# A change to a kernel

A Trainium2 kernel in raw Bass. Each change is traced through the code before it is run; then its result is given, and at the end why.

## The inputs

From the reference program:

~~~python
D_MODEL = 1024
BATCH = 1
SEQ = 512
DEPTH = 1
DEC_BATCH = 8
DEC_SEQ = 1
PAST_LEN = 256
PAGE_SIZE = 128
MIX_WIDTH = D_MODEL
SB_WIDTH = MIX_WIDTH // 2
SSM_WIDTH = MIX_WIDTH - SB_WIDTH
SB_HEAD_DIM = 64
SB_HEADS = SB_WIDTH // SB_HEAD_DIM
SB_BIAS_LO = -7.0
SB_BIAS_HI = -4.0
SSM_GROUP = 16
SSM_GROUPS = SSM_WIDTH // SSM_GROUP
SSM_STATE = 64
IN_WIDTH = 3 * SB_WIDTH + SSM_WIDTH
MEM_TOKENS = 256
MEM_HEADS = 4
MEM_HEAD_DIM = D_MODEL // MEM_HEADS
D_FF = ((8 * D_MODEL // 3 + 127) // 128) * 128
CONV_W = 3
BLOCK_Q = 128
EPS = 1e-6
DT_MIN = 1e-3
DT_MAX = 1e-1
kernel_name = "hymba_s5_stickbreaking_memxattn_convffn_step"
~~~

The reference program's inputs, by name, type and shape:

~~~text
x_prompt: float32 [1, 512, 1024]
x_sample: float32 [8, 1, 1024]
cache_sb_k: float32 [1, 20, 128, 8, 64]
cache_sb_v: float32 [1, 20, 128, 8, 64]
page_table: int32 [8, 2]
state_ssm_re: float32 [1, 8, 32, 64]
state_ssm_im: float32 [1, 8, 32, 64]
state_conv: float32 [1, 8, 2, 2816]
cache_mem_k: float32 [1, 8, 256, 4, 256]
cache_mem_v: float32 [1, 8, 256, 4, 256]
mem_prompt: float32 [1, 256, 1024]
g_mix: float32 [1, 1024]
w_in: float32 [1, 1024, 2048]
sb_bias: float32 [1, 8]
lam_re: float32 [1, 32, 64]
lam_im: float32 [1, 32, 64]
log_dt: float32 [1, 32]
b_re: float32 [1, 32, 64, 16]
b_im: float32 [1, 32, 64, 16]
c_re: float32 [1, 32, 16, 64]
c_im: float32 [1, 32, 16, 64]
d_skip: float32 [1, 512]
w_glu: float32 [1, 512, 512]
b_glu: float32 [1, 512]
g_sb_out: float32 [1, 512]
g_ssm_out: float32 [1, 512]
w_out: float32 [1, 1024, 1024]
g_mem_q: float32 [1, 1024]
g_mem_kv: float32 [1, 1024]
w_mq: float32 [1, 1024, 1024]
w_mk: float32 [1, 1024, 1024]
w_mv: float32 [1, 1024, 1024]
w_mo: float32 [1, 1024, 1024]
g_ffn: float32 [1, 1024]
w_gate: float32 [1, 1024, 2816]
w_up: float32 [1, 1024, 2816]
conv_w: float32 [1, 3, 2816]
conv_b: float32 [1, 2816]
w_down: float32 [1, 2816, 1024]
g_final: float32 [1024]
~~~

## The kernel

This version passes the check below. Parts that the changes do not touch are left out, as marked.

~~~python
from contextlib import ExitStack, contextmanager
import numpy as np
import concourse.bass as bass
from concourse import mybir
F32 = mybir.dt.float32
F32R = mybir.dt.float32r
I32 = mybir.dt.int32
ALU = mybir.AluOpType
ACT = mybir.ActivationFunctionType
AX = mybir.AxisListType
P = 128
D = 1024
KT = D // P
TP = 512
NS = 8
T = TP + NS
HALF = T // 2
EPS = 1e-6
SBW = 512
AT = SBW // P
HEADS = 8
DH = 64
PAGES = 2
PAIRS = 16
GP = 32
CH = 4
NCH = TP // CH
MT = 256
MH = 4
LANE = 32
FF = 2816
FT = FF // P
DOWN_CHUNKS = (8, 8, 6)
N_U, N_Q, N_K, N_V, N_GLU, N_MK, N_MV, N_OUT, N_MQ, N_MO, N_GU, N_DOWN, N_END = (
# ... lines 35 to 39 left out
COL = {}
# ... lines 41 to 44 left out
NCOL = _at
TWO_PI_INV = float(np.float32(1.0 / (2.0 * np.pi)))
ROUND = 12582912.0
TWO_PI_A = 6.28125
TWO_PI_B = 0.0019350051879882812
TWO_PI_C = float(2.0 * np.pi - 6.28125 - 0.0019350051879882812)
HALF_PI = float(np.pi / 2)
PI_IN = 3.1415925
class Order:
    def __init__(self, eng, sem):
        self.eng, self.sem, self.count = eng, sem, 0
    def done(self, ins):
        ins.then_inc(self.sem, 1)
        self.count = self.count + 1
        self.eng.wait_ge(self.sem, self.count)
    @contextmanager
    def loop(self, turns, per_turn):
        start = self.count
        with self.eng.Fori(0, turns) as i:
            self.count = i * per_turn + start
            yield i
        self.count = start + turns * per_turn
def build(nc, xT, memT, wblk, cols_d, bc_d, dskip_d, consts_d, pages_d, kpool, vpool, kmem, vmem,
          conv_prev_rows,
          y_out, k_out, v_out, vs_out, ssm_out_d, gate_out, conv_s0_out, mk_out, mv_out):
    ctx = ExitStack()
    s5ctx, midctx, xctx, ffctx, sbctx = (ExitStack() for _ in range(5))
    def sem(name):
        return ctx.enter_context(nc.semaphore(name))
    def sbuf(where, name, shape, dt=F32):
        return where.enter_context(nc.sbuf_tensor(name, shape, dt))
    with ctx:
        w_raw = sbuf(ctx, "w_raw", [P, 4, 1024])
        w_hi = sbuf(ctx, "w_hi", [P, 2, 1024], F32R)
        w_lo = sbuf(ctx, "w_lo", [P, 2, 1024], F32R)
        x = sbuf(ctx, "x", [P, KT, T])
        h_hi = sbuf(ctx, "h_hi", [P, KT, T], F32R)
        h_lo = sbuf(ctx, "h_lo", [P, KT, T], F32R)
        consts = sbuf(ctx, "consts", [P, 4, P])
        ident, ntri, nones, ones = (consts[:, i, :] for i in range(4))
        cols = sbuf(ctx, "cols", [P, NCOL])
        rinv = sbuf(ctx, "rinv", [P, T])
        rinv_col = sbuf(ctx, "rinv_col", [P, 5])
        acc = sbuf(ctx, "acc", [P, T])
        sq = sbuf(ctx, "sq", [P, T])
        cap = sbuf(ctx, "cap", [P, HEADS])
        never = sbuf(ctx, "never", [P, P])
        hmask = sbuf(ctx, "hmask", [P, HEADS])
        sel = sbuf(ctx, "sel", [P, 4, 4])
        page_ids = sbuf(ctx, "page_ids", [1, NS * PAGES], I32)
        ssm_out = sbuf(ctx, "ssm_out", [P, 2, PAIRS, NS + 1])
        qT = sbuf(sbctx, "qT", [P, AT, T])
        kT = sbuf(sbctx, "kT", [P, AT, T])
        vtok = sbuf(sbctx, "vtok", [P, 4, SBW])
        w2re = sbuf(s5ctx, "w2re", [P, PAIRS, P])
        w2im = sbuf(s5ctx, "w2im", [P, PAIRS, P])
        qre = sbuf(s5ctx, "qre", [P, PAIRS, CH, GP])
        qim = sbuf(s5ctx, "qim", [P, PAIRS, CH, GP])
        mt = sbuf(s5ctx, "mt", [P, PAIRS, P])
# ... lines 104 to 113 left out
        s5ctx.close()
        bmat = ere[:, :, :].rearrange("p k c -> p (k c)")[:, 0:1024].rearrange(
            "p (a k g) -> p a k g", a=2, k=PAIRS)
        ncim = ere[:, :, :].rearrange("p k c -> p (k c)")[:, 1024:1536].rearrange("p (k g) -> p k g", k=PAIRS)
        dskip = ere[:, :, :].rearrange("p k c -> p (k c)")[:, 1536:2048].rearrange("p (k g) -> p k g", k=PAIRS)
        wtre = sre[:, 0:PAIRS * P].rearrange("p (k j g) -> p k j g", k=PAIRS, j=CH)
        wtim = sim[:, 0:PAIRS * P].rearrange("p (k j g) -> p k j g", k=PAIRS, j=CH)
        sre3 = sre[:, :].rearrange("p (k c) -> p k c", k=PAIRS)
        sim3 = sim[:, :].rearrange("p (k c) -> p k c", k=PAIRS)
        uT = kT
        vs = w2re[0:NS, 0:4, :].rearrange("p k s -> p (k s)")
        tmp = vtok
        mkT = sbuf(midctx, "mkT", [P, KT, MT])
        mv = sbuf(midctx, "mv", [P, 2, D])
        memx = mv[:, :, :].rearrange("p a (b t) -> p (a b) t", t=MT)
        att = ExitStack()
        sp = sbuf(att, "sp", [P, 2, 1536])
        osb = sbuf(att, "osb", [P, AT, T])
        yT = sbuf(att, "yT", [P, AT, T])
        m_hi = sbuf(att, "m_hi", [P, KT, MT], F32R)
        m_lo = sbuf(att, "m_lo", [P, KT, MT], F32R)
        kpg = sbuf(att, "kpg", [P, 4, SBW])
        vpg = sbuf(att, "vpg", [P, 4, SBW])
        qdz = sbuf(att, "qdz", [P, AT, NS * LANE])
        dq = sbuf(att, "dq", [P, PAGES * P])
        az = sbuf(att, "az", [P, PAGES, NS, LANE])
        dz = sbuf(att, "dz", [P, 4, PAGES * NS * HEADS])
        rinv_m = sbuf(att, "rinv_m", [P, MT])
        att.close()
# ... lines 143 to 163 left out
        pj = ctx.enter_context(nc.psum_tensor("pj", [P, 4, 512], F32))
        aux = ctx.enter_context(nc.psum_tensor("aux", [P, 4, 512], F32))
# ... lines 166 to 168 left out
        consts_loaded = sem("consts_loaded")
# ... lines 170 to 211 left out
        vs_done = sem("vs_done")
        vs_read = sem("vs_read")
        states_done = sem("states_done")
        ssm_out_done = sem("ssm_out_done")
        y_done = sem("y_done")
        gelu_done = sem("gelu_done")
        y_hi_done = sem("y_hi_done")
        y_split = sem("y_split")
        qk_done = sem("qk_done")
        capped = sem("capped")
        soft_log = sem("soft_log")
        soft_done = sem("soft_done")
        never_built = sem("never_built")
        cum_done = sem("cum_done")
        a_exp = sem("a_exp")
        av_done = sem("av_done")
        o_read = sem("o_read")
        qdz_ready = sem("qdz_ready")
        masks_ready = sem("masks_ready")
        dq_copied = sem("dq_copied")
        dq_turned = sem("dq_turned")
        az_cleared = sem("az_cleared")
        dmask_ready = sem("dmask_ready")
        dx_done = sem("dx_done")
        dscore_pg = sem("dscore_pg")
# ... lines 237 to 278 left out
        def col(name, i=0, n=1):
            return cols[:, COL[name] + i:COL[name] + i + n]
        def h0(part, k):
            return col("h0_im" if part else "h0_re", NS * k, NS)
        def halves(ap):
            return ap.rearrange("p (a t) -> p a t", a=2)
        def slot(e):
            return pj[:, 2 * (e % 2):2 * (e % 2) + 2, 0:HALF]
        def raw_count(n, i=0, step=4):
            return 16 * (n // 4 + 1) + i * (16 * step // 4)
        REGION = [(0, 0, 512), (1, 128, 512), (2, 256, 512), (1, 0, 128)]
        sps = [sp[:, 0, :], sp[:, 1, :], mkT[:, :, :].rearrange("p k t -> p (k t)")[:, 0:1536]]
        def at(h, i, q0):
            bank, a, b = REGION[i]
            t = aux if h % 2 == 0 else pj
            return t[:, bank, a + q0 - 128 * i:b]
        def sp_at(h, i, q0):
            bank, a, b = REGION[i]
            return sps[h % 3][:, 512 * bank + a + q0 - 128 * i:512 * bank + b]
        def spans(h):
            t = aux if h % 2 == 0 else pj
            flat = t[:, :, :].rearrange("p b c -> p (b c)")
            return [(flat[:, a:b], sps[h % 3][:, a:b]) for a, b in ((0, 1024), (1280, 1536))]
        def page_of(m):
            c, t, s = m // 8, m // 4 % 2, m % 4
            return PAGES * (4 * c + s) + t
        def value_slot(m):
            return (vpg if m // 4 % 2 == 0 else kpg)[:, m % 4, :]
        def o_bank(pair):
            return (aux if pair % 2 == 0 else pj)[:, 3, :]
        block = ctx.enter_context(nc.Block())
        @block.sync
        def _(sp_eng):
            eng = sp_eng
            def load_block(n):
                if n >= 4:
                    eng.wait_ge(lo_done, n - 3)
                eng.dma_start(w_raw[:, n % 4, :], wblk[n]).then_inc(raw_loaded[n % 4], 16)
            def load_blocks(first, last):
                with eng.Fori(0, (last - first) // 4) as i:
                    for s in range(4):
                        eng.wait_ge(lo_done, first + s - 3 + i * 4)
                        eng.dma_start(w_raw[:, (first + s) % 4, :], wblk[i * 4 + (first + s)]).then_inc(
                            raw_loaded[(first + s) % 4], 16)
# ... lines 323 to 328 left out
            eng.dma_start(dskip[96:128], dskip_d).then_inc(s5_loaded, 16)
            eng.dma_start(consts[:, :, :], consts_d).then_inc(consts_loaded, 16)
            eng.dma_start(page_ids[:, :], pages_d).then_inc(pages_loaded, 16)
            eng.dma_start(conv_s0_out, conv_prev_rows).then_inc(stored, 16)
# ... lines 333 to 341 left out
            eng.wait_ge(pages_loaded, 16)
            def load_page(n, slot_, pool, loaded):
                page = eng.value_load(page_ids[0:1, n:n + 1], min_val=0, max_val=pool.shape[0] - 1)
                eng.dma_start(slot_, pool[bass.ds(page, 1)].rearrange("a p n -> (a p) n")).then_inc(loaded, 16)
            def load_keys(n):
                load_page(n, kpg[:, n % 4, :], kpool, kpg_loaded[n % 4])
            def load_values(m):
                n = page_of(m)
                load_page(n, value_slot(m), vpool, vpg_loaded[m % 8])
# ... lines 351 to 374 left out
            def load_kmem(b):
                eng.dma_start(kmd[:, b % 3, :], kmem[b]).then_inc(kmd_loaded[b % 3], 16)
            def load_vmem(b):
                eng.dma_start(vmd[:, b % 2, :], vmem[b]).then_inc(vmd_loaded[b % 2], 16)
# ... lines 379 to 396 left out
            eng.wait_ge(stored, 16 * 13)
        @block.gpsimd
        def _(pool):
            order = Order(pool, pool_order)
            def low(n, i=0):
                pool.wait_ge(hi_done, n + 1 + i * 4)
                nc.gpsimd.tensor_tensor(w_lo[:, n % 2, :], w_raw[:, n % 4, :], w_hi[:, n % 2, :].bitcast(F32),
                                        ALU.subtract).then_inc(lo_done, 1)
            nc.gpsimd.memset(u_first[:, :, :], 0.0)
            nc.gpsimd.memset(u_last[:, :, :], 0.0).then_inc(u_zeroed, 1)
            nc.gpsimd.memset(mt[:, :, :], 0.0).then_inc(mt_zeroed, 1)
            order.done(nc.gpsimd.memset(never[:, :], 0.0))
            nc.gpsimd.affine_select(out=never[:, :], in_=never[:, :], compare_op=ALU.is_gt, fill=-1e30, base=0,
                                    pattern=[[1, P]], channel_multiplier=-1).then_inc(never_built, 1)
            low(0)
            low(1)
            low(2)
            pool.wait_ge(powers_done, 1)
            pool.wait_ge(s5_loaded, 48)
            for i in range(CH):
                lre = sm[:, 2 * i, :].unsqueeze(2).broadcast_to([P, PAIRS, GP])
                lim = sm[:, 2 * i + 1, :].unsqueeze(2).broadcast_to([P, PAIRS, GP])
                cre, cim = cmat[:, 0], cmat[:, 1]
                qr, qi = qre[:, :, i, :], qim[:, :, i, :]
                t = q_tmp[:, :, :]
                nc.gpsimd.tensor_tensor(qr, cre, lre, ALU.mult)
                order.done(nc.gpsimd.tensor_tensor(t, cim, lim, ALU.mult))
                order.done(nc.gpsimd.tensor_tensor(qr, qr, t, ALU.subtract))
                low(3 + 3 * i)
                nc.gpsimd.tensor_tensor(qi, cim, lre, ALU.mult)
                order.done(nc.gpsimd.tensor_tensor(t, cre, lim, ALU.mult))
                order.done(nc.gpsimd.tensor_tensor(qi, qi, t, ALU.add))
                low(4 + 3 * i)
                nc.gpsimd.tensor_scalar(qi, qi, -1.0, 0.0, ALU.mult, ALU.add).then_inc(q_built, 1)
                low(5 + 3 * i)
            for n in range(15, 18):
                low(n)
            with pool.Fori(0, (N_END - N_MK) // 4) as i:
                for s in range(4):
                    low(N_MK + s, i)
        @block.tensor
        def _(pe):
            def three(parts, first, last):
                for out, s_hi, s_lo, m_hi_, m_lo_ in parts:
                    pe.matmul(out, s_hi, m_hi_, start=first, stop=False)
                    pe.matmul(out, s_hi, m_lo_, start=False, stop=False)
                    ins = pe.matmul(out, s_lo, m_hi_, start=False, stop=last)
                return ins
            def wide_three(out, stationary, moving, first, last):
                pe.matmul(out, stationary[0], moving[0], start=first, stop=False, skip_group_check=True)
                pe.matmul(out, stationary[0], moving[1], start=False, stop=False, skip_group_check=True)
                return pe.matmul(out, stationary[1], moving[0], start=False, stop=last, skip_group_check=True)
            def weight(n, kt, width=P):
                return (w_hi[:, n % 2, kt * width:(kt + 1) * width], w_lo[:, n % 2, kt * width:(kt + 1) * width])
            def ready(n, e, i=0):
                pe.wait_ge(lo_done, n + 1 + i * 4)
                if e >= 2:
                    pe.wait_ge(evacuated, e - 1 + i * 4)
            def project(n, e, i=0, split_from=None):
                ready(n, e, i)
                for kt in range(KT):
                    if split_from is not None:
                        pe.wait_ge(h_split, split_from + kt + 1)
                    hi, lo = weight(n, kt)
                    ins = three([(slot(e)[:, a, :], hi, lo, halves(h_hi[:, kt, :])[:, a, :],
                                  halves(h_lo[:, kt, :])[:, a, :]) for a in range(2)], kt == 0, kt == KT - 1)
                ins.then_inc(block_done, 1)
            def feature_sums(bank, widths):
                at_ = 0
                for b, w in enumerate(widths):
                    ins = pe.matmul(aux[:, bank + b, 0:w], ones, acc[:, at_:at_ + w], start=True, stop=True)
                    at_ += w
                return ins
            project(0, 0, split_from=0)
            pe.wait_ge(consts_loaded, 16)
            pe.wait_ge(acc_added, 8)
            feature_sums(0, (HALF, HALF))
            for i in range(4):
                pe.matmul(aux[:, 2, i:i + 1], acc[:, P * i:P * (i + 1)], ones[:, 0:1], start=True, stop=True)
            ins = pe.matmul(aux[0:NS, 2, 4:5], acc[:, TP:T], ones[:, 0:1], start=True, stop=True)
            ins.then_inc(stats_done, 1)
            for n in range(1, 4):
                project(n, n)
            pe.wait_ge(wt_built, 1)
            pe.wait_ge(root_done, 1)
            for g in range(8):
                b, wt = g // 2, (wtre, wtim)[g % 2]
                if g >= 4:
                    pe.wait_ge(w2_copied, g - 3)
                for r in range(4):
                    ins = pe.transpose(aux[:, g % 4, P * r:P * (r + 1)],
                                       wt[:, 4 * b + r].rearrange("p j g -> p (j g)"), ident)
                ins.then_inc(wt_turned, 1)
            pe.wait_ge(w2_copied, 5)
            pe.wait_ge(negc_done, 1)
            for k in range(PAIRS):
                out = aux[:, 0, GP * k:GP * (k + 1)]
                pe.matmul(out, wtre[:, k].rearrange("p j g -> p (j g)"), cmat[:, 0, k, :], start=True, stop=False)
                ins = pe.matmul(out, wtim[:, k].rearrange("p j g -> p (j g)"), ncim[:, k, :], start=False, stop=True)
            ins.then_inc(kernel_done, 1)
            def chunk_states(b):
# ... lines 498 to 502 left out
                if b >= 2:
                    pe.wait_ge(v_read, b - 1)
                for part, w2 in enumerate((w2re, w2im)):
                    for r in range(4):
                        k = 4 * b + r
# ... lines 508 to 542 left out
            def group(q):
                return slice(GP * q, GP * (q + 1))
# ... lines 545 to 556 left out
            for a in range(4):
                for term in range(3):
                    for q in range(4):
# ... lines 560 to 562 left out
                        ins = pe.matmul(pj[group(q), 0, NS * a:NS * (a + 1)], stationary, moving,
                                        start=(a == 0 and term == 0), stop=(a == 3 and term == 2),
                                        skip_group_check=True)
            ins.then_inc(y_done, 1)
            def scores(h):
                pair, r0 = h // 2, DH * (h % 2)
                if h == 0:
                    pe.wait_ge(gelu_done, 1)
                    pe.wait_ge(evacuated, 16)
                if h >= 2:
                    pe.wait_ge(a_exp, h - 1)
                for i in range(4):
                    pe.matmul(at(h, i, P * i), kT[r0:r0 + DH, pair, P * i:P * (i + 1)],
                              qT[r0:r0 + DH, pair, P * i:TP], start=(i < 3), stop=False,
                              skip_group_check=True)
                for i in range(4):
                    ins = pe.matmul(at(h, i, P * i)[:, 0:P], ident, never[:, :], start=False, stop=(i == 3),
                                    skip_group_check=True)
                ins.then_inc(qk_done, 1)
            def cumulate(h):
                pe.wait_ge(soft_done, h + 1)
                for i in range(4):
                    for j in range(i, 4):
                        ins = pe.matmul(at(h, i, P * j), ntri if i == j else nones, sp_at(h, j, P * j),
                                        start=False, stop=(j == 3), skip_group_check=True)
                ins.then_inc(cum_done, 1)
            def values(h):
                pair, r0 = h // 2, DH * (h % 2)
                pe.wait_ge(a_exp, h + 1)
                if h % 2 == 0 and pair >= 2:
                    pe.wait_ge(o_read, pair - 1)
                for i in range(4):
                    ins = pe.matmul(o_bank(pair)[r0:r0 + DH, P * i:TP], vtok[:, i, DH * h:DH * (h + 1)],
                                    sp_at(h, i, P * i), start=(i == 0), stop=(i == 3), skip_group_check=True)
                ins.then_inc(av_done, 1)
            def dcol(t, b, pair):
                at_ = (t * NS + b) * HEADS + 2 * pair
                return slice(at_, at_ + 2)
            def decode_scores(n):
                b, t = n // PAGES, n % PAGES
                pe.wait_ge(kpg_loaded[n % 4], 16 * (n // 4 + 1))
                for pair in range(AT):
                    at_ = LANE * b + 14 - 2 * b
                    ins = pe.matmul(aux[LANE * pair:LANE * (pair + 1), 0, P * t:P * (t + 1)],
                                    qdz[:, pair, at_:at_ + LANE], kpg[:, n % 4, P * pair:P * (pair + 1)],
                                    start=(n == 0), stop=(n == NS * PAGES - 1), skip_group_check=True)
                ins.then_inc(dscore_pg, 1)
            def decode_values(g):
                c, t = divmod(g, 2)
                for s in range(4):
                    m = 4 * g + s
                    pe.wait_ge(vpg_loaded[m % 8], 16 * (m // 8 + 1))
                for s in range(4):
                    flat = az[:, t].rearrange("p b w -> p (b w)")
                    at_ = LANE * (4 * c + s) + 8 - 8 * c
                    ins = pe.matmul(aux[LANE * s:LANE * (s + 1), 1, :], flat[:, at_:at_ + LANE],
                                    value_slot(4 * g + s), start=(g == 0), stop=(g == 3), skip_group_check=True)
                ins.then_inc(dav_pg, 1)
            pe.wait_ge(never_built, 1)
            scores(0)
            scores(1)
# ... lines 624 to 631 left out
            for g in range(2):
                pe.wait_ge(lo_done, N_GLU + g + 1)
                for j in range(2):
# ... lines 635 to 637 left out
                    if e == N_GLU:
                        pe.wait_ge(acc_added, 12)
                        pe.matmul(aux[:, 2, 0:MT], ones, acc[:, 0:MT], start=True, stop=False)
                        pe.matmul(aux[:, 2, 0:MT], ones, acc[:, MT:2 * MT], start=False, stop=True).then_inc(
                            stats_done, 1)
                    pe.wait_ge(evacuated, e - 1)
# ... lines 644 to 658 left out
            def memory_keys(m):
                n, e = N_MK + m, N_MK + 2 + m
                ready(n, e)
                for kt in range(KT):
                    hi, lo = weight(n, kt)
                    ins = three([(slot(e)[:, 0, 0:MT], hi, lo, m_hi[:, kt, :], m_lo[:, kt, :])],
                                kt == 0, kt == KT - 1)
                ins.then_inc(block_done, 1)
# ... lines 667 to 670 left out
            W = NS * HEADS
            for t, ones_ in ((0, ntri), (1, nones)):
                pe.matmul(aux[:, 0, 2 * P:2 * P + W], ones_, dz[:, 1, W * t:W * (t + 1)], start=(t == 0), stop=(t == 1))
            pe.matmul(aux[:, 0, 2 * P + W:2 * P + 2 * W], ntri, dz[:, 1, W:2 * W], start=True, stop=True).then_inc(
                dcum_done, 1)
            memory_keys(2)
# ... lines 677 to 699 left out
            with pe.Fori(0, 2) as i:
                for s in range(4):
                    n = N_MV + s
                    pe.wait_ge(lo_done, n + 1 + i * 4)
                    if s % 2 == 0:
                        pe.wait_ge(evacuated, i * 4 + (N_MV + 2) if s == 2 else i * 3 + (N_MV + 1))
                    pair, part = divmod(s, 2)
                    for tt in range(2):
# ... lines 708 to 723 left out
            def mem_scores(h):
                if h == 0:
                    pe.wait_ge(evacuated, N_MO + 2)
                    pe.wait_ge(root_done, 5)
                if h >= 2:
                    pe.wait_ge(p_exp, 4 * (h - 1))
                for qt in range(4):
                    for dd in range(2):
                        ins = pe.matmul(aux[:, 2 * (h % 2) + qt // 2, MT * (qt % 2):MT * (qt % 2 + 1)],
                                        qm[:, 2 * h + dd, P * qt:P * (qt + 1)], mkT[:, 2 * h + dd, :],
                                        start=(dd == 0), stop=(dd == 1))
                ins.then_inc(s_done, 1)
            def lane(h):
                return slice(LANE * h, LANE * (h + 1))
            def window(f, b):
                at_ = LANE * b + NS - 1 - b
                return qz[f // 4][:, f % 4, at_:at_ + LANE]
            def decode_keys(b):
                pe.wait_ge(kmd_loaded[b % 3], 16 * (b // 3 + 1))
                for dd in range(2):
                    for h in range(MH):
                        f = 2 * h + dd
                        ins = pe.matmul(pj[lane(h), 3, 0:MT], window(f, b), kmd[:, b % 3, MT * f:MT * (f + 1)],
                                        start=(b == 0 and dd == 0), stop=(b == NS - 1 and dd == 1),
                                        skip_group_check=True)
                ins.then_inc(kmd_used, 1)
            def memory_decode_values(b):
                pe.wait_ge(vmd_loaded[b % 2], 16 * (b // 2 + 1))
                for t in range(2):
                    flat = pz[:, t].rearrange("p c w -> p (c w)")
                    for h in range(MH):
                        at_ = LANE * (MH * b + h) + NS - 1 - b
                        ins = pe.matmul(pj[lane(h), 1, 0:MT], flat[:, at_:at_ + LANE],
                                        vmd[:, b % 2, D * t + MT * h:D * t + MT * (h + 1)],
                                        start=(b == 0 and t == 0), stop=(b == NS - 1 and t == 1),
                                        skip_group_check=True)
                ins.then_inc(vmd_used, 1)
# ... lines 761 to 825 left out
        def _(act):
            order = Order(act, act_order)
            def high(n, i=0, step=4):
                act.wait_ge(raw_loaded[n % 4], raw_count(n, i, step))
                if n >= 2:
                    act.wait_ge(block_done, n - 1 + i * step)
                nc.scalar.activation(w_hi[:, n % 2, :], w_raw[:, n % 4, :], ACT.Copy).then_inc(hi_done, 1)
            def square(src, width, j, i=0, per=0):
                if not (isinstance(j, int) and j == 0):
                    act.wait_ge(acc_added, j + i * per)
                nc.scalar.activation(sq[:, 0:width], src, ACT.Square).then_inc(sq_ready, 1)
            def root(group, out, src, features):
                act.wait_ge(stats_done, group + 1)
                nc.scalar.activation(out, src, ACT.Sqrt, scale=1.0 / features, bias=eps_col).then_inc(root_done, 1)
            def split_high(kt, gain):
                nc.scalar.activation(h_hi[:, kt, :], x[:, kt, :], ACT.Copy, scale=col(gain, kt)).then_inc(
                    h_hi_done, 1)
            eps_col = EPS
# ... lines 844 to 905 left out
            for a in range(AT):
                nc.scalar.activation(h_hi[:, AT + a, :], yT[:, a, :], ACT.Copy).then_inc(y_hi_done, 1)
            def soft(h):
                act.wait_ge(capped, h + 1)
                for _, run in spans(h):
                    ins = nc.scalar.activation(run, run, ACT.Exp, bias=col("sb_bias", h))
                order.done(ins)
                for _, run in spans(h):
                    ins = nc.scalar.activation(run, run, ACT.Ln, bias=1.0)
                ins.then_inc(soft_log, 1)
# ... lines 916 to 962 left out
            for s in range(8):
                kt = (AT + s) % KT
                act.wait_ge(mix_scaled, s + 1)
                src = yT if kt >= AT else osb
                nc.scalar.activation(h_hi[:, kt, :], src[:, kt % AT, :], ACT.Copy).then_inc(h_hi_done, 1)
                high(N_MV + 2 + s)
            def residual(base, j0):
                with act.Fori(0, 2) as i:
                    for s in range(4):
                        high(base + 2 + s, i)
                        act.wait_ge(evacuated, base + 3 + s + i * 4)
                        square(x[:, i * 4 + s, :], T, j0 + s, i, 4)
            def next_norm(group, gain, free):
                act.wait_ge(block_done, free)
                for kt in range(KT):
                    split_high(kt, gain)
                    if kt == 1:
                        root(group, halves(rinv[:, :]), sums01, D)
# ... lines 981 to 985 left out
            def mem_exp(h):
                act.wait_ge(smax_done, h + 1)
                if h >= 2:
                    act.wait_ge(pt_done, 2 * (h - 1))
                for qt in range(4):
                    nc.scalar.activation(prob[:, h % 2, qt, :],
                                         aux[:, 2 * (h % 2) + qt // 2, MT * (qt % 2):MT * (qt % 2 + 1)], ACT.Exp,
                                         bias=stat[:, h % 2, 0, qt:qt + 1],
                                         accum_out=stat[:, h % 2, 1, qt:qt + 1]).then_inc(p_exp, 1)
# ... lines 995 to 999 left out
            for h in range(MH):
# ... lines 1001 to 1014 left out
                act.wait_ge(o_done, h + 1)
                nc.scalar.activation(h_hi[:, 2 * h:2 * h + 2, 0:TP], pj[:, 2:4, :], ACT.Copy).then_inc(o_hi, 1)
            act.wait_ge(do_turned, 1)
            do_tiles = pj[:, 0, 0:2 * P].rearrange("p (d h r) -> p h d r", d=2, h=MH)[:, :, :, 0:NS]
# ... lines 1019 to 1047 left out
        def _(dve):
            order = Order(dve, dve_order)
            tt, ts, stt = nc.vector.tensor_tensor, nc.vector.tensor_scalar, nc.vector.scalar_tensor_tensor
            def add_square(j, first, width=T, group=0, i=0, per=0):
                dve.wait_ge(sq_ready, j + 1 + i * per)
                if first:
                    if group:
                        dve.wait_ge(stats_done, group)
                    nc.vector.tensor_copy(acc[:, 0:width], sq[:, 0:width]).then_inc(acc_added, 1)
                else:
                    dve.wait_ge(acc_added, j + i * per)
                    tt(acc[:, 0:width], acc[:, 0:width], sq[:, 0:width], ALU.add).then_inc(acc_added, 1)
            def split_low(kt, gain, at_):
                dve.wait_ge(h_hi_done, at_)
                stt(out=h_lo[:, kt, :], in0=x[:, kt, :], scalar=col(gain, kt), in1=h_hi[:, kt, :].bitcast(F32),
                    op0=ALU.mult, op1=ALU.subtract).then_inc(h_split, 1)
            def invert(group, out=None):
                dve.wait_ge(root_done, group + 1)
                out = rinv[:, :] if out is None else out
                nc.vector.reciprocal(out, out).then_inc(rinv_done, 1)
                dve.wait_ge(rinv_done, group + 1)
            def v(i):
                return sm[:, i, :]
            def cmul(out_re, out_im, a_re, a_im, b_re, b_im, t, signal=None):
                tt(t[0], a_re, b_re, ALU.mult)
                tt(t[1], a_im, b_im, ALU.mult)
                tt(t[2], a_re, b_im, ALU.mult)
                order.done(tt(t[3], a_im, b_re, ALU.mult))
                tt(out_re, t[0], t[1], ALU.subtract)
                ins = tt(out_im, t[2], t[3], ALU.add)
                if signal is None:
                    order.done(ins)
                else:
                    ins.then_inc(signal, 1)
                    dve.wait_ge(signal, 1)
# ... lines 1083 to 1127 left out
            def wide(i):
                return v(i).unsqueeze(2).broadcast_to([P, PAIRS, GP])
# ... lines 1130 to 1176 left out
            def project_read(n):
                dve.wait_ge(block_done, n + 1)
                if n < N_K:
                    stt(out=halves(qT[:, n - N_Q, :]), in0=slot(n), scalar=DH ** -0.5, in1=halves(rinv[:, :]),
                        op0=ALU.mult, op1=ALU.mult).then_inc(evacuated, 1)
                else:
                    tt(halves(kT[:, n - N_K, :]), slot(n), halves(rinv[:, :]), ALU.mult).then_inc(evacuated, 1)
            def pairs_of(e, b):
                return e[:, 4 * b:4 * b + 4, :].rearrange("p k c -> p (k c)")
# ... lines 1186 to 1203 left out
            def turn_back(b):
                er, ei = pairs_of(ere, b), pairs_of(eim, b)
                t = [tmp[:, i, :] for i in range(4)]
                tw = [a.rearrange("p (k c) -> p k c", k=4) for a in t]
                out_re, out_im = (a[:, 4 * b:4 * b + 4, 1:NCH + 1] for a in (sre3, sim3))
                tt(t[0], t[1], er, ALU.mult)
                order.done(tt(t[2], t[3], ei, ALU.mult))
                order.done(tt(out_re, tw[0], tw[2], ALU.subtract))
                tt(t[0], t[1], ei, ALU.mult)
                order.done(tt(t[2], t[3], er, ALU.mult))
                tt(out_im, tw[0], tw[2], ALU.add).then_inc(states_done, 1)
                dve.wait_ge(states_done, b + 1)
# ... lines 1216 to 1227 left out
            cmul(out_re, out_im, h0s[0], h0s[1], lam1[0], lam1[1], t)
            for part, out in enumerate((out_re, out_im)):
                ins = tt(out, out, aux[:, 0, P * part:P * (part + 1)].rearrange("p (k b) -> p k b", b=NS), ALU.add)
            ins.then_inc(vs_read, 1)
            nc.vector.tensor_copy(ssm_out[:, 0, :, NS:NS + 1], sre3[:, :, NCH:NCH + 1]).then_inc(ssm_out_done, 1)
# ... lines 1233 to 1235 left out
                dve.wait_ge(block_done, N_V + 2 * pair + 2)
                if pair == 1:
                    ts(vs, aux[0:NS, 1, :], rinv_col[0:NS, 4:5], None, ALU.mult).then_inc(vtail_read, 1)
                tt(vtok[:, :, 2 * P * pair:2 * P * (pair + 1)],
                   pj[:, 2 * pair:2 * pair + 2, :].rearrange("p b (t c) -> p (b t) c", t=2),
                   rinv_col[:, 0:4].unsqueeze(2).broadcast_to([P, 4, 2 * P]), ALU.mult).then_inc(evacuated, 2)
            dve.wait_ge(y_done, 5)
            nc.vector.memset(az[:, :, :, :], 0.0).then_inc(az_cleared, 1)
            order.done(nc.vector.memset(qdz[:, :, :], 0.0))
            slots = qdz[:, :, :].rearrange("p a (b w) -> p a b w", w=LANE)
            nc.vector.tensor_copy(slots[0:DH, :, :, 14], qT[0:DH, :, TP:T])
            nc.vector.tensor_copy(slots[DH:P, :, :, 15], qT[DH:P, :, TP:T]).then_inc(qdz_ready, 1)
            nc.vector.tensor_reduce(hmask[:, :], ident.rearrange("p (m h) -> p h m", h=HEADS), AX.X, ALU.add)
            nc.vector.tensor_reduce(sel[:, :, :].rearrange("p s c -> p (s c)"), ident.rearrange("p (m h) -> p m h", h=HEADS),
                                    AX.X, ALU.add).then_inc(masks_ready, 1)
            order.done(ts(cap[:, :], col("sb_bias", 0, HEADS), -1.0, 40.0, ALU.mult, ALU.add))
            for a in range(AT):
                dve.wait_ge(y_hi_done, a + 1)
                tt(h_lo[:, AT + a, :], yT[:, a, :], h_hi[:, AT + a, :].bitcast(F32), ALU.subtract).then_inc(
                    y_split, 1)
            def read_pair(pair):
                dve.wait_ge(av_done, 2 * pair + 2)
                nc.vector.tensor_copy(osb[:, pair, 0:TP], o_bank(pair)).then_inc(o_read, 1)
            def cap_scores(h):
                dve.wait_ge(qk_done, h + 1)
                if h == 2:
                    dve.wait_ge(kv_stored, 16 * 3)
                if h >= 3:
                    dve.wait_ge(av_done, h - 2)
                for src, run in spans(h):
                    ins = ts(run, src, cap[:, h:h + 1], None, ALU.min)
                ins.then_inc(capped, 1)
            cap_scores(0)
            cap_scores(1)
            for h in range(HEADS):
                if h >= 2:
                    cap_scores(h)
                dve.wait_ge(soft_log, h + 1)
                for src, run in spans(h):
                    ins = stt(out=run, in0=src, scalar=col("sb_bias", h), in1=run, op0=ALU.add, op1=ALU.max)
                ins.then_inc(soft_done, 1)
                if h >= 3 and h % 2 == 1:
                    read_pair((h - 3) // 2)
                if 2 <= h < 6:
                    add_square(8 + h - 2, h == 2, 2 * MT, 1)
            read_pair(3)
            invert(1, rinv_m[:, :])
            for kt in range(KT):
                stt(out=memx[:, kt, :], in0=memx[:, kt, :], scalar=col("g_mem_kv", kt), in1=rinv_m[:, :],
                    op0=ALU.mult, op1=ALU.mult).then_inc(m_scaled, 1)
            for m in range(AT):
                dve.wait_ge(sig_done, m + 1)
                tt(halves(yT[:, m, :]), slot(m), halves(yT[:, m, :]), ALU.mult).then_inc(evacuated, 1)
            def split_memory(first, last):
                for kt in range(first, last):
                    dve.wait_ge(m_hi_done, kt + 1)
                    tt(m_lo[:, kt, :], memx[:, kt, :], m_hi[:, kt, :].bitcast(F32), ALU.subtract).then_inc(m_split, 1)
            def read_keys(m):
                dve.wait_ge(block_done, N_MK + m + 1)
                nc.vector.tensor_copy(mkT[:, m, :], slot(N_MK + 2 + m)[:, 0, 0:MT]).then_inc(evacuated, 1)
# ... lines 1296 to 1340 left out
            for s in range(8):
# ... lines 1342 to 1349 left out
                src = yT if kt >= AT else osb
                tt(h_lo[:, kt, :], src[:, kt % AT, :], h_hi[:, kt, :].bitcast(F32), ALU.subtract).then_inc(h_split, 1)
            def residual(base, group, j0):
                for s in range(8):
                    dve.wait_ge(block_done, base + s + 1)
                    tt(halves(x[:, s, :]), slot(s), halves(x[:, s, :]), ALU.add).then_inc(evacuated, 1)
                    add_square(j0 + s, s == 0, T, group)
            def next_norm(group, gain, at_):
                split_low(0, gain, at_ + 1)
                split_low(1, gain, at_ + 2)
                invert(group)
                for kt in range(2, KT):
                    split_low(kt, gain, at_ + kt + 1)
# ... lines 1363 to 1379 left out
            def mem_max(h):
                dve.wait_ge(s_done, h + 1)
                if h >= 2:
                    dve.wait_ge(p_ready, h - 1)
                banks = aux[:, 2 * (h % 2):2 * (h % 2) + 2, :].rearrange("p b (q k) -> p (b q) k", q=2)
                nc.vector.tensor_reduce(stat[:, h % 2, 0, :], banks, AX.X, ALU.max, negate=True).then_inc(
                    smax_done, 1)
            def mem_norm(h):
                dve.wait_ge(p_exp, 4 * (h + 1))
                order.done(nc.vector.reciprocal(stat[:, h % 2, 2, :], stat[:, h % 2, 1, :]))
                tt(prob[:, h % 2], prob[:, h % 2],
                   stat[:, h % 2, 2, :].unsqueeze(2).broadcast_to([P, 4, MT]), ALU.mult).then_inc(p_ready, 1)
# ... lines 1392 to 1395 left out
            dve.wait_ge(kmd_used, NS)
            nc.vector.tensor_reduce(dstat[:, 0:1], pj[:, 3, 0:MT], AX.X, ALU.max, negate=True).then_inc(
                drow_max, 1)
            dve.wait_ge(drow_exp, 1)
            order.done(nc.vector.reciprocal(dstat[:, 2:3], dstat[:, 1:2]))
            ts(drow[:, :], drow[:, :], dstat[:, 2:3], None, ALU.mult).then_inc(drow_ready, 1)
            for h in range(MH):
# ... lines 1403 to 1405 left out
                tt(h_lo[:, 2 * h:2 * h + 2, 0:TP], pj[:, 2:4, :], h_hi[:, 2 * h:2 * h + 2, 0:TP].bitcast(F32),
                   ALU.subtract).then_inc(o_lo, 1)
                if h + 2 < MH:
                    mem_norm(h + 2)
            dve.wait_ge(do_hi, 1)
            tt(h_lo[:, :, TP:T].rearrange("p (h d) b -> p h d b", d=2),
               pj[:, 0, 0:2 * P].rearrange("p (d h r) -> p h d r", d=2, h=MH)[:, :, :, 0:NS],
               h_hi[:, :, TP:T].rearrange("p (h d) b -> p h d b", d=2).bitcast(F32),
               ALU.subtract).then_inc(do_lo, 1)
            residual(N_MO, 5, 28)
            next_norm(5, "g_ffn", 24)
            nc.vector.memset(gate[:, :, 0:2], 0.0).then_inc(gate_pads, 1)
            dve.wait_ge(gate_pads, 1)
            with order.loop(FT // 2, 4) as i:
                for c in range(2):
                    def tap(name):
                        return cols[:, bass.ds(i * 2 + (COL[name] + c), 1)]
                    def prev(r):
                        return cols[:, bass.ds(i * (4 * NS) + (COL["conv_prev"] + 2 * NS * c + NS * r), NS)]
# ... lines 1425 to 1440 left out
                    tt(a_lo[:, i * 2 + c, :], conv[:, c, :], a_hi[:, i * 2 + c, :].bitcast(F32),
                       ALU.subtract).then_inc(a_split, 1)
            for m in range(KT):
                e = N_DOWN + 2 + m
# ... lines 1445 to 1451 left out
def kernel(**inputs):
# ... lines 1453 to 1456 left out
    def tiles(m):
        return m.T.reshape(-1, P, m.shape[0]).transpose(1, 0, 2)
    def column_block(w, c, width=P):
        b = w[:, c * width:(c + 1) * width].reshape(-1, P, width).transpose(1, 0, 2).reshape(P, -1)
        return np.pad(b, ((0, 0), (0, 1024 - b.shape[1])))
    w_in = a["w_in"][0]
    def half_blocks(w):
        return [column_block(w[D // 2 * part:D // 2 * (part + 1)], c, 2 * P)
                for c in range(w.shape[1] // (2 * P)) for part in range(2)]
# ... lines 1466 to 1475 left out
    def vector(v):
        return v.reshape(-1, P).T
    def states(m):
        m = m.reshape((PAIRS, 2, 64) + m.shape[2:])
        return np.moveaxis(m, 0, 2).reshape((P, PAIRS) + m.shape[3:])
    conv_w = a["conv_w"][0]
    parts = dict(
        g_mix=vector(a["g_mix"][0]), g_mem_q=vector(a["g_mem_q"][0]), g_mem_kv=vector(a["g_mem_kv"][0]),
        g_ffn=vector(a["g_ffn"][0]), g_final=vector(a["g_final"]), g_sb=vector(a["g_sb_out"][0]),
        g_ssm=vector(a["g_ssm_out"][0]), b_glu=vector(a["b_glu"][0]),
        conv_w0=vector(conv_w[0]), conv_w1=vector(conv_w[1]), conv_w2=vector(conv_w[2]),
        conv_b=vector(a["conv_b"][0]),
# ... lines 1488 to 1502 left out
    consts = np.stack([np.eye(P), -np.tril(np.ones((P, P))), -np.ones((P, P)), np.ones((P, P))], axis=1)
    kc, vc = a["cache_sb_k"][0], a["cache_sb_v"][0]
    km, vm = a["cache_mem_k"][0], a["cache_mem_v"][0]
    data = [
        tiles(np.concatenate([a["x_prompt"][0], a["x_sample"][:, 0]])),
        tiles(a["mem_prompt"][0]),
        np.stack(blocks), cols, bc.reshape(P, 4, PAIRS, GP), dskip, consts.astype(f),
        a["page_table"].reshape(1, -1),
        kc.reshape(-1, P, AT, P).transpose(0, 3, 2, 1).reshape(-1, P, SBW),
# ... lines 1512 to 1520 left out
    for i, m in enumerate(data):
        arrays[f"in_{i}"] = np.ascontiguousarray(m)
        args.append(nc.dram_tensor(f"in_{i}", m.shape, mybir.dt.from_np(m.dtype), kind="ExternalInput").ap())
    for i, shape in enumerate(shapes):
        args.append(nc.dram_tensor(f"out_{i}", shape, F32, kind="ExternalOutput").ap())
# ... lines 1526 to 1528 left out
    def rows(m):
        return m.transpose(2, 1, 0).reshape(m.shape[2], -1)
# ... lines 1531 to 1542 left out
~~~

## The check

Each version is built for the chip and then run in the instruction-level simulator with its race detector on. The run must end, and the outputs must be finite and agree with the reference within bounds. A version can fail by a data race, a semaphore race, a deadlock, NaN or inf, wrong values, a read of memory that it has not written, or a refusal by the build. The simulator fills memory that was never written with NaN and refuses most reads of bytes that still belong to an earlier tile.

## Change 1, to the kernel above

~~~diff
--- before.py
+++ after.py
@@ -80,14 +80,19 @@
         x = sbuf(ctx, "x", [P, KT, T])
         h_hi = sbuf(ctx, "h_hi", [P, KT, T], F32R)
         h_lo = sbuf(ctx, "h_lo", [P, KT, T], F32R)
+        with ExitStack() as under:
+            consts_r = sbuf(under, "consts_r", [P, 3, P], F32R)
         consts = sbuf(ctx, "consts", [P, 4, P])
         ident, ntri, nones, ones = (consts[:, i, :] for i in range(4))
+        ident_r, ntri_r, nones_r = (consts_r[:, i, :] for i in range(3))
         cols = sbuf(ctx, "cols", [P, NCOL])
         rinv = sbuf(ctx, "rinv", [P, T])
         rinv_col = sbuf(ctx, "rinv_col", [P, 5])
         acc = sbuf(ctx, "acc", [P, T])
         sq = sbuf(ctx, "sq", [P, T])
         cap = sbuf(ctx, "cap", [P, HEADS])
+        with ExitStack() as under:
+            never_r = sbuf(under, "never_r", [P, P], F32R)
         never = sbuf(ctx, "never", [P, P])
         hmask = sbuf(ctx, "hmask", [P, HEADS])
         sel = sbuf(ctx, "sel", [P, 4, 4])
@@ -123,10 +128,14 @@
         uT = kT
         vs = w2re[0:NS, 0:4, :].rearrange("p k s -> p (k s)")
         tmp = vtok
+        with ExitStack() as under:
+            sp_lo2 = sbuf(under, "sp_lo2", [P, 1536], F32R)
         mkT = sbuf(midctx, "mkT", [P, KT, MT])
         mv = sbuf(midctx, "mv", [P, 2, D])
         memx = mv[:, :, :].rearrange("p a (b t) -> p (a b) t", t=MT)
         att = ExitStack()
+        with ExitStack() as under:
+            sp_lo = sbuf(under, "sp_lo", [P, 2, 1536], F32R)
         sp = sbuf(att, "sp", [P, 2, 1536])
         osb = sbuf(att, "osb", [P, AT, T])
         yT = sbuf(att, "yT", [P, AT, T])
@@ -221,6 +230,9 @@
         capped = sem("capped")
         soft_log = sem("soft_log")
         soft_done = sem("soft_done")
+        sp_hi_done = sem("sp_hi_done")
+        sp_split = sem("sp_split")
+        consts_rounded = sem("consts_rounded")
         never_built = sem("never_built")
         cum_done = sem("cum_done")
         a_exp = sem("a_exp")
@@ -295,6 +307,16 @@
         def sp_at(h, i, q0):
             bank, a, b = REGION[i]
             return sps[h % 3][:, 512 * bank + a + q0 - 128 * i:512 * bank + b]
+        def hi_at(h, i, q0):
+            bank, a, b = REGION[i]
+            return sp_hi(h)[:, 512 * bank + a + q0 - 128 * i:512 * bank + b]
+        def lo_at(h, i, q0):
+            bank, a, b = REGION[i]
+            return lo_of(h)[:, 512 * bank + a + q0 - 128 * i:512 * bank + b]
+        def lo_of(h):
+            return (sp_lo[:, 0, :], sp_lo[:, 1, :], sp_lo2[:, :])[h % 3]
+        def sp_hi(h):
+            return (h_hi, h_lo)[h % 2][:, 0:4, :].rearrange("p a t -> p (a t)")[:, 0:1536]
         def spans(h):
             t = aux if h % 2 == 0 else pj
             flat = t[:, :, :].rearrange("p b c -> p (b c)")
@@ -406,8 +428,11 @@
             nc.gpsimd.memset(u_last[:, :, :], 0.0).then_inc(u_zeroed, 1)
             nc.gpsimd.memset(mt[:, :, :], 0.0).then_inc(mt_zeroed, 1)
             order.done(nc.gpsimd.memset(never[:, :], 0.0))
-            nc.gpsimd.affine_select(out=never[:, :], in_=never[:, :], compare_op=ALU.is_gt, fill=-1e30, base=0,
-                                    pattern=[[1, P]], channel_multiplier=-1).then_inc(never_built, 1)
+            order.done(nc.gpsimd.affine_select(out=never[:, :], in_=never[:, :], compare_op=ALU.is_gt, fill=-1e30,
+                                               base=0, pattern=[[1, P]], channel_multiplier=-1))
+            nc.gpsimd.tensor_copy(never_r[:, :], never[:, :]).then_inc(never_built, 1)
+            pool.wait_ge(consts_loaded, 16)
+            nc.gpsimd.tensor_copy(consts_r[:, :, :], consts[:, 0:3, :]).then_inc(consts_rounded, 1)
             low(0)
             low(1)
             low(2)
@@ -478,6 +503,7 @@
             for n in range(1, 4):
                 project(n, n)
             pe.wait_ge(wt_built, 1)
+            pe.wait_ge(consts_rounded, 1)
             pe.wait_ge(root_done, 1)
             for g in range(8):
                 b, wt = g // 2, (wtre, wtim)[g % 2]
@@ -576,15 +602,16 @@
                               qT[r0:r0 + DH, pair, P * i:TP], start=(i < 3), stop=False,
                               skip_group_check=True)
                 for i in range(4):
-                    ins = pe.matmul(at(h, i, P * i)[:, 0:P], ident, never[:, :], start=False, stop=(i == 3),
+                    ins = pe.matmul(at(h, i, P * i)[:, 0:P], ident_r, never_r[:, :], start=False, stop=(i == 3),
                                     skip_group_check=True)
                 ins.then_inc(qk_done, 1)
             def cumulate(h):
-                pe.wait_ge(soft_done, h + 1)
+                pe.wait_ge(sp_split, h + 1)
                 for i in range(4):
                     for j in range(i, 4):
-                        ins = pe.matmul(at(h, i, P * j), ntri if i == j else nones, sp_at(h, j, P * j),
-                                        start=False, stop=(j == 3), skip_group_check=True)
+                        for part in (hi_at(h, j, P * j), lo_at(h, j, P * j)):
+                            ins = pe.matmul(at(h, i, P * j), ntri_r if i == j else nones_r, part,
+                                            start=False, stop=(j == 3), skip_group_check=True)
                 ins.then_inc(cum_done, 1)
             def values(h):
                 pair, r0 = h // 2, DH * (h % 2)
@@ -1245,6 +1272,7 @@
             slots = qdz[:, :, :].rearrange("p a (b w) -> p a b w", w=LANE)
             nc.vector.tensor_copy(slots[0:DH, :, :, 14], qT[0:DH, :, TP:T])
             nc.vector.tensor_copy(slots[DH:P, :, :, 15], qT[DH:P, :, TP:T]).then_inc(qdz_ready, 1)
+            dve.wait_ge(consts_rounded, 1)
             nc.vector.tensor_reduce(hmask[:, :], ident.rearrange("p (m h) -> p h m", h=HEADS), AX.X, ALU.add)
             nc.vector.tensor_reduce(sel[:, :, :].rearrange("p s c -> p (s c)"), ident.rearrange("p (m h) -> p m h", h=HEADS),
                                     AX.X, ALU.add).then_inc(masks_ready, 1)
@@ -1256,6 +1284,8 @@
             def read_pair(pair):
                 dve.wait_ge(av_done, 2 * pair + 2)
                 nc.vector.tensor_copy(osb[:, pair, 0:TP], o_bank(pair)).then_inc(o_read, 1)
+            def parts(h):
+                return [(run, sp_hi(h)[:, a:b], lo_of(h)[:, a:b]) for (a, b), (_, run) in zip(((0, 1024), (1280, 1536)), spans(h))]
             def cap_scores(h):
                 dve.wait_ge(qk_done, h + 1)
                 if h == 2:
@@ -1274,6 +1304,14 @@
                 for src, run in spans(h):
                     ins = stt(out=run, in0=src, scalar=col("sb_bias", h), in1=run, op0=ALU.add, op1=ALU.max)
                 ins.then_inc(soft_done, 1)
+                dve.wait_ge(soft_done, h + 1)
+                for run, hi, _ in parts(h):
+                    ins = nc.vector.tensor_copy(hi, run)
+                ins.then_inc(sp_hi_done, 1)
+                dve.wait_ge(sp_hi_done, h + 1)
+                for run, hi, lo in parts(h):
+                    ins = tt(lo, run, hi.bitcast(F32), ALU.subtract)
+                ins.then_inc(sp_split, 1)
                 if h >= 3 and h % 2 == 1:
                     read_pair((h - 3) // 2)
                 if 2 <= h < 6:
~~~

### Trace

1. The hunks in order.
- Allocation: `consts_r` [P,3,P] F32R is opened and closed in `under` just before `consts`; `ident_r, ntri_r, nones_r` are its slices.
- `never_r` [P,P] F32R, likewise before `never`.
- `sp_lo2` [P,1536] F32R, likewise before `mkT`.
- `sp_lo` [P,2,1536] F32R, likewise before `sp`.
- Semaphores `sp_hi_done`, `sp_split`, `consts_rounded`.
- Helpers `hi_at`, `lo_at`, `lo_of`, `sp_hi`; the last views `h_hi` or `h_lo` `[:, 0:4, :]`, columns 0:1536.
- GpSimd: `affine_select` goes under `order.done`; a copy `never` to `never_r` increments `never_built`; a copy `consts[:, 0:3, :]` to `consts_r` increments `consts_rounded`.
- TensorE waits `consts_rounded` before the `wt` transposes.
- `scores` uses `ident_r, never_r`; `cumulate` waits `sp_split` and issues a hi and a lo matmul per (i, j).
- VectorE waits `consts_rounded` before the `hmask` reduce.
- `parts(h)` pairs run, hi, lo.
- VectorE head loop: copy to `hi`, subtract into `lo`.

2. Placement. Each `under` is closed before the next `sbuf` call, so its bytes are free again, as with `s5ctx.close()` and `att.close()` in the kernel. The intended overlay is `consts_r` on `consts[:, 0:3]` (1536 bytes), `never_r` on `never` (512), `sp_lo2` on the first 6144 of the 8192 bytes of `mkT`, `sp_lo` on `sp` (12288). Then `lo_of(h)` covers the bytes of `sps[h % 3]`. No space is added.

3. The GpSimd copies. Both are exact in-place copies with a cast, on SBUF only. `order.done` separates `affine_select` from the copy. `consts_loaded` >= 16 separates the DMA from the copy. The values are 0, 1, -1 and -1e30; rounding -1e30 leaves a mask. `ones` is `consts[:, 3, :]`, outside the written 1536 bytes, so `feature_sums` has no conflict. The printed `ident` reads on TensorE follow `pe.wait_ge(consts_rounded, 1)`, and VectorE's reduces follow its own wait. The semaphore is incremented once and waited at 1. No cycle forms: the `consts` DMA is issued with no printed wait on GpSimd between it and the earlier loads' first blocks.

4. Names on shared bytes. After the copy, bytes 0:1536 of `consts` were last written as `consts_r`. Still read under the old name: `pe.transpose(..., ident)`, the two VectorE `tensor_reduce` calls that read `ident` (into `hmask` and into `sel`), and `ntri`, `nones` against `dz`. Does the rule on bytes belonging to an earlier tile refuse them? The passing kernel overlays only in sequence, each printed overlay written under its name first. Here names alternate. A refusal (G) at the first `pe.transpose` with `ident` is possible; how the simulator treats raw overlaid tensors in detail is not printed. `never` is not read again in the printed lines. In the other direction, `lo` is written as `sp_lo` before `cumulate` reads it, and `values` reads `sp_at` after `a_exp`, whose writer is left out.

5. Operand legality. The new matmuls have F32R on both sides and 128 output partitions, as in `three`. Widths: `at(h, i, P*j)` spans `b - a - 128*(j - i)`, so 512, 384, 256, 128 for i = 0. `hi_at(h, j, P*j)` spans `b - a` of REGION[j]: 512, 384, 256, 128. They agree. The operands are produced as F32R by GpSimd and VectorE, like `w_lo` and `h_lo`. One doubt: `ident` is now consumed as F32 from bytes written as F32R, and the group in `at(h, ...)` mixes F32 score matmuls with F32R ones; the Trainium skill does not say that either is refused. `stop=(j == 3)` now appears on both parts; the Trainium skill page "PSUM — Partial Sum Buffer" states that `last_mm` has no effect on the bits, and `skip_group_check=True` is kept.

6. Ranges. `parts` writes columns 0:1024 and 1280:1536. `cumulate` reads 0:512 (j=0), 640:1024 (j=1), 1280:1536 (j=2), 512:640 (j=3). All are written. `sp_hi` has 4 × 520 = 2080 columns, so 1536 fits and stays below slot `AT`, where `h_hi[:, AT + a, :]` and `h_lo[:, AT + a, :]` hold y. The subtraction is in place at the same addresses; hi + lo restores the value.

7. VectorE chain and counts. h=0: `soft_done` 1, `sp_hi_done` 1, `sp_split` 1; h=4: 5 each; h=7: 8 each. Each wait follows its own increment. The copy follows the `stt` by a wait, the subtraction follows the copy by a wait. The later exp that overwrites `sps[h % 3]` has to follow `cumulate(h)` through `cum_done`, which follows `sp_split`.

8. First writes of `sp_hi`. At h=0 VectorE overwrites `h_hi[:, 0:4]`, at h=1 `h_lo[:, 0:4]`. The earlier readers are TensorE projections and, for `h_hi`, VectorE's own `split_low`. `scores(0)` waits `evacuated` >= 16, and VectorE passed `block_done` >= `N_V + 2*pair + 2` before this code, so those reads are ordered. The chunk code at lines 508 to 562 is left out; `dve.wait_ge(y_done, 5)` follows it.

9. Reuse of `sp_hi`. `sp_hi(h)` and `sp_hi(h - 2)` are the same bytes. At h=2 the copy overwrites what `cumulate(0)` reads. Is that ordered? `cap_scores(2)` waits `qk_done` >= 3; `scores(2)` waits `a_exp` >= 1; `a_exp` 1 reads the result of `cumulate(0)` and so lies behind `cum_done`. At h=7, `qk_done` >= 8 follows `a_exp` >= 6, behind `cumulate(5)`. The line `pe.wait_ge(a_exp, h - 1)` covers it, given that unprinted exp. Overwriting `sps[h % 3]` at `cap_scores(h)` waits `av_done` >= h - 2, later than `cumulate(h - 3)`.

10. Last reads of `sp_hi`. `cumulate(6)` and `cumulate(7)` read `h_hi`, `h_lo` slots 0:4. The next printed writers are the mix stage (kt 0 to 3 from `osb`), which needs `osb` from `read_pair(3)`, behind `av_done` >= 8. The GLU contracts over y, which sits in slots 4 to 7; its matmul lines 644 to 658 are left out.

11. `soft_done` timing. It is still incremented before the split. Any unprinted waiter on `soft_done` that touches `sps` would now be early; the only printed waiter was `cumulate`, which moved. The TensorE order at lines 624 to 631 is left out; `sp_split` h+1 depends on nothing beyond what `soft_done` h+1 needed, so no new cycle arises.

12. Scratch view of `lo` after `cumulate`. The bytes were last written as `sp_lo`; `values` reads them as `sp` only after the exp rewrites them. If that exp covers `spans(h)`, the four `sp_at(h, i, P*i)` ranges of step 6 are rewritten under `sp`. At h=3, `cap_scores` writes `run` before any read.

13. Weighing. Semaphore counts, ranges and orderings close. What stays open is step 4: `consts` is filled by DMA, then its first 1536 bytes are taken over by `consts_r`, and `ident` is read under `consts` on every schedule at `pe.transpose(aux[:, g % 4, ...], wt..., ident)`. The check refuses most reads of bytes that belong to another tile, and `consts_r` was allocated earlier, was released, and wrote last. That read comes before any attention code, and no line rewrites `consts`. A build refusal over a released tensor or mixed F32 and F32R use is a second possibility, and a pass remains possible if only addresses are tracked. The forecast is a refused read of `ident`.

Verdict before the run: it reads memory that it has not written, or goes out of bounds (chance of passing: 36 in 100).

### Result

The version read memory that it had not written, or went out of bounds.

~~~text
RuntimeError: Attempt to read data for sbuf tensor consts (id: 13) accessed memory that's potentially conflicting with
  - consts_r (line 75, 
~~~

## Trying a fix

Steps 4 and 13 found this fault. The refused reader in the cut message is `consts` (id 13), the conflicting owner `consts_r`; its statement is not shown. The repair tried here gives `ident`, `ntri` and `nones` the last writer's name, so their shared definition is the place.

~~~diff
--- before.py
+++ after.py
@@ -84,6 +84,7 @@
             consts_r = sbuf(under, "consts_r", [P, 3, P], F32R)
         consts = sbuf(ctx, "consts", [P, 4, P])
-        ident, ntri, nones, ones = (consts[:, i, :] for i in range(4))
         ident_r, ntri_r, nones_r = (consts_r[:, i, :] for i in range(3))
+        ident, ntri, nones = (m.bitcast(F32) for m in (ident_r, ntri_r, nones_r))
+        ones = consts[:, 3, :]
         cols = sbuf(ctx, "cols", [P, NCOL])
         rinv = sbuf(ctx, "rinv", [P, T])
~~~

Every use of the three names now reads `consts_r` bytes as F32, after the printed waits on `consts_rounded`; the values 0, 1 and -1 are unchanged, and `ones` keeps bytes that no copy rewrites. No byte or count is added. Remaining risks are a left-out early reader of `ident`, a left-out read of `never`, and the unprinted exp that must rewrite `sps` before `values`. A pass is likelier than not. Chance of passing: 75 in 100.

The patched version passed the check.

The run confirms that reading `ident`, `ntri` and `nones` through `consts_r` closes the refused read; the patched version was not run on a chip. By the code the addresses, values and waits are as before, so the patch only quiets the check, giving up no overlap and no part of the change. A separate place for `consts_r`, at 1536 bytes per partition, would also serve if space allows; that was not tried.

## Why change 1 failed

The rule comes from the check and the message: most reads under one tensor's name are refused when the bytes were last written under another's. In the kernel before the change, no printed line laid a second tensor over `consts`, so the same reads were clean. The refused read is likely `pe.transpose(..., ident)`, the first printed use after `pe.wait_ge(consts_rounded, 1)`.

By the code, only the checker objects: the printed reads of `ident` wait on `consts_rounded`, and the bytes still hold 0, 1 and -1, assuming F32R rounding keeps them (not run on a chip).

The trace in hindsight. Step 4 decided it and step 13 ranked it first. Step 3's "exact" copies and step 6's "hi + lo restores the value" hold only as far as F32R rounding allows, and step 3 itself lets -1e30 be rounded. The result settles step 4's doubt: the simulator tracks overlaid raw tensors by name, not only by address. The version ran, so the build refused neither the released tensors nor the F32 and F32R mix of step 5. The patched version keeps the `sp_lo` overlay and the `sp_hi` reuse, and the simulator reported no fault in what steps 8 to 12 weigh. Step 2 inferred the placement from the kernel's pattern, and the message bears it out for `consts_r`. Steps 7 to 12 rested partly on left-out lines, chiefly the exp behind `a_exp`.

To carry over. When a change overlays a second SBUF tensor on a live one and writes through the new name, list every later read of those bytes and check that each uses the last writer's name or follows a rewrite under its own.
